# A change to a kernel

A Trainium2 kernel in raw Bass. Each change is traced through the code before it is run; then its result is given, and at the end why.

## The inputs

From the reference program:

~~~python
D_MODEL = 1024
BATCH = 1
SEQ = 1024
DEPTH = 2
DEC_BATCH = 1
DEC_SEQ = 32
PAST_LEN = 512
CHUNK = 64
ROPE_THETA = 10000.0
EPS = 1e-6
NEG_BIG = -1e30
LB_FLOOR = 1e-20
H_A = 6
DA = 32
DV_A = 64
H_B = 5
D_B = 64
H_I = 4
D_I = 64
TOPK_MAX = 256
H_C = 5
DK_C = 64
DV_C = 64
MIX = H_A * DV_A + H_B * D_B + H_C * DV_C
D_FF = 2816
CONV_W = 3
QB_A = 128
QB_B = CHUNK
IN_SIZES = (H_A * 2 * DA, H_A * 2 * DA, H_A * DV_A,
            H_B * D_B, H_B * D_B, H_B * D_B,
            H_I * D_I, D_I, H_I,
            H_C * DK_C, H_C * DK_C, H_C * DV_C, H_C * DV_C)
W_IN = int(sum(IN_SIZES))
IN_OFFSETS = tuple(int(o) for o in np.cumsum(IN_SIZES)[:-1])
kernel_name = "hymba_style_diff_dsa_hgrn2_streaming_step"
F32 = jnp.float32
_drawn_inputs = setup_inputs
def setup_inputs(seed: int = 0) -> dict:
    key = jax.random.key(seed)
    ks = jax.random.split(key, 25)
    def nrm(k, shape, scale):
        return scale * jax.random.normal(k, shape, F32)
    return {
        "x_prompt": nrm(ks[0], (BATCH, SEQ, D_MODEL), 1.0),
        "x_sample": nrm(ks[1], (DEC_BATCH, DEC_SEQ, D_MODEL), 1.0),
        "cache_a_k": nrm(ks[2], (DEPTH, DEC_BATCH, PAST_LEN, H_A, 2 * DA), 1.0),
        "cache_a_v": nrm(ks[3], (DEPTH, DEC_BATCH, PAST_LEN, H_A, DV_A), 1.0),
        "cache_b_k": nrm(ks[4], (DEPTH, DEC_BATCH, PAST_LEN, H_B, D_B), 1.0),
        "cache_b_v": nrm(ks[5], (DEPTH, DEC_BATCH, PAST_LEN, H_B, D_B), 1.0),
        "cache_b_kidx": nrm(ks[6], (DEPTH, DEC_BATCH, PAST_LEN, D_I), 1.0),
        "state_c": nrm(ks[7], (DEPTH, DEC_BATCH, H_C, DK_C, DV_C), 0.3),
        "state_ffn_conv": nrm(ks[8], (DEPTH, DEC_BATCH, CONV_W - 1, D_FF), 1.0),
        "norm1": 1.0 + nrm(ks[9], (DEPTH, D_MODEL), 0.02),
        "w_in": nrm(ks[10], (DEPTH, D_MODEL, W_IN), D_MODEL ** -0.5),
        "lam_q1": nrm(ks[11], (DEPTH, DA), 0.1),
        "lam_k1": nrm(ks[12], (DEPTH, DA), 0.1),
        "lam_q2": nrm(ks[13], (DEPTH, DA), 0.1),
        "lam_k2": nrm(ks[14], (DEPTH, DA), 0.1),
        "a_norm": 1.0 + nrm(ks[15], (DEPTH, DV_A), 0.02),
        "c_lower": nrm(ks[16], (DEPTH, H_C * DK_C), 0.1),
        "c_norm": 1.0 + nrm(ks[17], (DEPTH, DV_C), 0.02),
        "w_out": nrm(ks[18], (DEPTH, MIX, D_MODEL), 0.5 * MIX ** -0.5),
        "norm2": 1.0 + nrm(ks[19], (DEPTH, D_MODEL), 0.02),
        "ffn_up": nrm(ks[20], (DEPTH, D_MODEL, 2 * D_FF), D_MODEL ** -0.5),
        "ffn_conv_w": nrm(ks[21], (DEPTH, CONV_W, D_FF), CONV_W ** -0.5),
        "ffn_conv_b": nrm(ks[22], (DEPTH, D_FF), 0.01),
        "ffn_down": nrm(ks[23], (DEPTH, D_FF, D_MODEL), 0.5 * D_FF ** -0.5),
        "final_norm": 1.0 + nrm(ks[24], (D_MODEL,), 0.02),
    }
def setup_inputs(seed=0):
    import zlib
    import numpy as np
    out = dict(_drawn_inputs(seed))
    spreads = {}
    factors = {'state_c': 3.891,
     'lam_q2': 3.852,
     'lam_k2': 5.946,
     'a_norm': 7.896,
     'c_norm': 24.656,
     'norm2': 2.79,
     'ffn_conv_b': 8.0,
     'final_norm': 8.109,
     'cache_b_k': 2.905}
    for name, (base, spread) in spreads.items():
        noise = np.random.default_rng([zlib.crc32(name.encode()), seed]).standard_normal(out[name].shape)
        drawn = base * np.exp(spread * noise) if base else spread * noise
        out[name] = jnp.asarray(drawn.astype(out[name].dtype))
    for name, factor in factors.items():
        out[name] = (out[name] * factor).astype(out[name].dtype)
    return out
~~~

## The kernel

This version passes the check below. Parts that the changes do not touch are left out, as marked.

~~~python
import concourse.bass as bass
from concourse import mybir
from contextlib import ExitStack
F32 = mybir.dt.float32
ALU = mybir.AluOpType
ACT = mybir.ActivationFunctionType
AX = mybir.AxisListType.X
P = 128
L, DM, TP, TS, PAST = 2, 1024, 1024, 32, 512
T = TP + TS
NJ, JW = 3, 352
KD = DM // P
HA, HB, HC, HI, D = 6, 5, 5, 4, 64
DFF = 2816
NF = DFF // P
NT = TP // P
# ... lines 17 to 19 left out
TOP_P, TOP_S = 256, (PAST + TS) // 4
# ... lines 21 to 25 left out
UNITS = [(i * P, P, (i + 1) * P) for i in range(NT)] + [(TP, TS, PAST + TS)]
NU = len(UNITS)
KEY0 = [0] * NT + [TP]
VT0 = [0] * NT + [NT]
GROUPS = [[list(range(a, min(a + 4, -(-nk // P)))) for a in range(0, -(-nk // P), 4)] for _, _, nk in UNITS]
GEND = [sum(len(g) for g in GROUPS[:i + 1]) for i in range(NU)]
NG = GEND[-1]
BOFF = [sum(u[2] for u in UNITS[:i]) for i in range(NU)]
NBIAS = sum(u[2] for u in UNITS)
# ... lines 35 to 38 left out
class Signal:
    every = []
    def __init__(self, ctx, nc, name, per=1):
        self.sem, self.per = ctx.enter_context(nc.semaphore(name)), per
        Signal.every.append(self)
    def at(self, n, k=None):
        return (n + 3) * self.per if k is None else (n + 2) * self.per + k
class Chain:
    def __init__(self, eng, sem, base=0):
        self.eng, self.sem, self.base, self.n = eng, sem, base, 0
# ... lines 49 to 65 left out
def build(nc, io):
    ctx = ExitStack()
    Signal.every = []
    with ctx:
        made = []
        def sb(c, name, shape):
            made.append(name)
            again = made.count(name) - 1
            return c.enter_context(nc.sbuf_tensor(name + str(again) * bool(again), shape, F32))
        def sem(name):
            return ctx.enter_context(nc.semaphore(name))
        def sig(name, per=1):
            return Signal(ctx, nc, name, per)
        ident = sb(ctx, "ident", [P, P])
# ... lines 80 to 93 left out
        PS = ctx.enter_context(nc.psum_tensor("PS", [P, 8, 512], F32))
        projT, projN = io["projT"], io["projN"]
        s_const, s_x = sem("s_const"), sem("s_x")
        HOLD[:] = [sem("waits_passed")]
        s_chain_setup, s_lowexp = sem("s_chain_setup"), sem("s_lowexp")
        s_par, s_lam, s_lamexp, s_chain_lam = sem("s_par"), sem("s_lam"), sem("s_lamexp"), sem("s_chain_lam")
        norm_sq, norm_used, norm_sum = sig("norm_sq", 8), sig("norm_used", 8), sig("norm_sum", 3)
        norm_root, norm_inv, norm_step = sig("norm_root"), sig("norm_inv"), sem("norm_step")
        pw_in = [sig("pw_in0", 16 * 10), sig("pw_in1", 16 * 9)]
        pt_mm, pt_ev = sig("pt_mm", 3), sig("pt_ev", 3)
        pt_swap, pt_sin, pt_cos, pt_sum = sig("pt_swap", 3), sig("pt_sin", 3), sig("pt_cos"), sig("pt_sum")
        pt_out = [sig("pt_out0", 16), sig("pt_out1", 16)]
        rope_in = sem("rope_in")
        pn_in = [sig("pn_in0", 16), sig("pn_in1", 16)]
        pn_mm, pn_ev = sig("pn_mm", 9), sig("pn_ev", 9)
        pn_out = [sig("pn_out0", 32), sig("pn_out1", 32)]
        ix_in, ix_dots, ix_relu, ix_acc = sem("ix_in"), sig("ix_dots", 28), sig("ix_relu", 28), sig("ix_acc", 28)
        ix_step, ix_pick = sem("ix_step"), sem("ix_pick")
        att = {}
        for g, maps in (("a", 2), ("b", 1)):
            att[g] = dict(
# ... lines 115 to 121 stand in the diff
        c_att, c_attd, c_attc = sig("c_att", NU), sig("c_attd", NU), sig("c_attc", NU)
        c_o, c_su, c_s, c_tail = sig("c_o", NU), sig("c_su", NU), sig("c_s", NU), sig("c_tail")
        c_out = [sig("c_out0", 16), sig("c_out1", 16)]
        c_abs, c_dstep = sem("c_abs"), sem("c_dstep")
        mg_in, mg_sq, mg_ss, mg_root, mg_silu = sem("mg_in"), sem("mg_sq"), sem("mg_ss"), sem("mg_root"), sem("mg_silu")
        mg_step, mg_cat, mg_tr, mg_ev = sem("mg_step"), sem("mg_cat"), sig("mg_tr", 18), sig("mg_ev", 18)
        sig_add = {}
        for g in ("wo", "wd"):
            sig_add[g] = dict(inn=[sig(f"{g}_in0", 16), sig(f"{g}_in1", 16)], mm=sig(f"{g}_mm", 3), add=sig(f"{g}_add", 3))
        up_in = [sig("up_in0", 16), sig("up_in1", 16)]
        up_a, up_g, up_ev, up_conv = sig("up_a", 3), sig("up_g", 3), sig("up_ev", 3), sig("up_conv")
        up_silu, up_mul, up_step, up_zero = sig("up_silu"), sig("up_mul", 3), sem("up_step"), sem("up_zero")
        up_tail = sem("up_tail")
        s_y, s_yout = sem("s_y"), sem("s_yout")
        with nc.Block() as block:
            consts = [(ident, "ident"), (ones, "ones"), (swapA, "swapA"), (swapB, "swapB"), (lmask, "lmask"),
                      (bmask, "bmask"), (fgain, "fgain"), (clow, "clow")]
            @block.sync
            def _(sp):
                for t, name in consts:
# ... lines 142 to 151 left out
            def _(act):
                act.wait_ge(s_chain_setup, 3)
                nc.scalar.activation(lower[:], lower[:], ACT.Exp).then_inc(s_lowexp, 1)
            @block.vector
            def _(dve):
# ... lines 157 to 161 left out
                step(nc.vector.tensor_tensor(lower[:], clow[:], mx.unsqueeze(1).to_broadcast([D, L, HC]), ALU.subtract))
                dve.wait_ge(s_lowexp, 1)
                step(nc.vector.tensor_tensor(sm, lower[:, 0, :], lower[:, 1, :], ALU.add))
                step(nc.vector.reciprocal(mx, sm))
                step(nc.vector.tensor_tensor(lbf[:], lower[:], mx.unsqueeze(1).to_broadcast([D, L, HC]), ALU.mult))
                step(nc.vector.tensor_tensor(lower[:, 0, :], lbf[:, 0, :], lbf[:, 0, :], ALU.subtract))
                step(nc.vector.tensor_tensor(sm, lbf[:, 0, :], lbf[:, 1, :], ALU.add))
                step(nc.vector.tensor_tensor(lower[:, 1, :], sm, lbf[:, 0, :], ALU.subtract))
                step(nc.vector.tensor_scalar(omlb[:], lower[:], -1.0, 1.0, ALU.mult, ALU.add))
                step(nc.vector.tensor_scalar(lbf[:], lower[:], 1e-20, None, ALU.max))
        def rms_norm(n, gain, dst, extra=None):
            with ExitStack() as c:
                sq = sb(c, "sq", [P, 2, T])
                inv = sb(c, "inv", [P, T])
                with nc.Block() as block:
                    @block.scalar
                    def _(act):
# ... lines 179 to 182 left out
                        nc.scalar.activation(inv[:].rearrange("p (j w) -> p j w", j=NJ), PS[:, 0:NJ, 0:JW], ACT.Sqrt,
                                             bias=epst[:], scale=1.0 / DM).then_inc(norm_root.sem, 1)
                    @block.tensor
                    def _(pe):
                        for k in range(KD):
                            pe.wait_ge(norm_sq.sem, norm_sq.at(n, k + 1))
                            for j in range(NJ):
                                mm = nc.tensor.matmul(PS[:, j, 0:JW], ones[:], sq[:, k % 2, cols(j)],
# ... lines 191 to 197 left out
                    def _(dve):
                        dve.wait_ge(norm_root.sem, norm_root.at(n))
                        nc.vector.reciprocal(inv[:], inv[:]).then_inc(norm_inv.sem, 1)
                        dve.wait_ge(norm_inv.sem, norm_inv.at(n))
                        for k in range(KD):
                            nc.vector.scalar_tensor_tensor(dst[:, k, :], xT[:, k, :], gain[:, k:k + 1], inv[:],
                                                           ALU.mult, ALU.mult).then_inc(norm_step, 1)
                    if extra:
                        extra(block)
        def load_params(l):
            with nc.Block() as block:
                @block.sync
                def _(sp):
                    sp.dma_start(par[:], io["params"][bass.ds(l, 1)].rearrange("o p c -> p (o c)")).then_inc(s_par, 16)
# ... lines 212 to 214 left out
                def _(act):
                    act.wait_ge(s_lam, l + 1)
                    nc.scalar.activation(par[:, P_LAM:P_LAM + 2], par[:, P_LAM:P_LAM + 2], ACT.Exp).then_inc(s_lamexp, 1)
                @block.vector
                def _(dve):
# ... lines 220 to 223 left out
                    step(nc.vector.tensor_tensor(par[:, P_LAM:P_LAM + 32], lam[:, 0, 0, :], lam[:, 0, 1, :], ALU.mult))
                    step(nc.vector.tensor_tensor(par[:, P_LAM + 32:P_LAM + 64], lam[:, 1, 0, :], lam[:, 1, 1, :], ALU.mult))
# ... lines 226 to 231 left out
        def project_features(l, xn):
            with ExitStack() as c:
# ... lines 234 to 238 left out
                with nc.Block() as block:
# ... lines 240 to 293 left out
                    def _(dve):
                        dve.wait_ge(rope_in, l * 64 + 64)
                        hold(dve)
                        def rope(n, s, k, t, swap, rows):
                            N, R = l * NPT + n, l * 14 + n
                            dve.wait_ge(pt_out[s].sem, pt_out[s].at(l * (10 - s) + k - 1))
                            for j in range(NJ):
                                dve.wait_ge(pt_swap.sem, pt_swap.at(R, j + 1))
                                nc.vector.tensor_tensor(out[:rows, s, cols(j)], PS[:rows, 6 + j % 2, 0:JW],
                                                        tab[:rows, t + 1, cols(j)], ALU.mult).then_inc(pt_sin.sem, 1)
# ... lines 304 to 327 left out
        def project_tokens(l, xn):
            with ExitStack() as c:
                w = sb(c, "nw", [P, 2, KD, CW])
                out = sb(c, "nout", [P, 2, NT + 1, CW])
                with nc.Block() as block:
# ... lines 333 to 341 left out
                    def _(pe):
                        def chunk(n, s, k):
                            N = l * NC4 + n
                            pe.wait_ge(pn_in[s].sem, pn_in[s].at(l * 2 + k))
                            for i in range(NU):
                                q0, nq, _ = UNITS[i]
# ... lines 348 to 354 left out
                    def _(act):
                        def evac(n, s, k):
# ... lines 357 to 367 left out
                            act.dma_start(rows[:, TP:T, :].rearrange("a p c -> p (a c)"),
                                           out[:TS, s, NT, :]).then_inc(pn_out[s].sem, 16)
# ... lines 370 to 373 left out
        def index_scores(l, bias):
# ... lines 375 to 377 left out
            with ExitStack() as c:
# ... lines 379 to 381 left out
                rl = sb(c, "rl", [P, 2, TP])
                work = sb(c, "work", [P, TP])
                top = sb(c, "top", [P, 8])
                nload = 6
                with nc.Block() as block:
                    @block.sync
                    def _(sp):
                        pt = projT[bass.ds(l, 1)]
                        pn = projN[bass.ds(l, 1), :, C_IW:C_IW + HI]
                        for dst, src in (
                                (iq[:], pt[:, R_IQ:R_IQ + HI * D, :].rearrange("a (h p) t -> p (a h) t", p=D)),
                                (ik[:, 0:TP], pt[:, R_IK:R_IK + D, 0:TP].rearrange("a p t -> p (a t)")),
                                (ik[:, TP + PAST:], pt[:, R_IK:R_IK + D, TP:T].rearrange("a p t -> p (a t)")),
                                (ik[:, TP:TP + PAST], io["kidx"][bass.ds(l, 1)].rearrange("a p t -> p (a t)")),
                                (iw[:, 0:NT, :], pn[:, 0:TP, :].rearrange("a (i p) c -> p (a i) c", p=P)),
                                (iw[:TS, NT, :], pn[:, TP:T, :].rearrange("a p c -> p (a c)"))):
                            sp.dma_start(dst, src).then_inc(ix_in, 16)
# ... lines 399 to 401 left out
                    def _(pe):
                        pe.wait_ge(ix_in, (l + 1) * 16 * nload)
                        for y, i in enumerate(units):
                            q0, nq, nk = UNITS[i]
                            for h in range(HI):
                                pe.wait_ge(ix_relu.sem, ix_relu.at(l, 4 * y + h - 1))
                                hold(pe)
                                for a in range(0, nk, 512):
                                    b = min(nk, a + 512)
                                    mm = nc.tensor.matmul(PS[:nq, 2 * (h % 2) + a // 512, 0:b - a], iq[:, h, q0:q0 + nq],
# ... lines 412 to 414 left out
                    def _(act):
                        for y, i in enumerate(units):
                            q0, nq, nk = UNITS[i]
                            for h in range(HI):
                                act.wait_ge(ix_dots.sem, ix_dots.at(l, 4 * y + h + 1))
                                act.wait_ge(ix_acc.sem, ix_acc.at(l, 4 * y + h - 1))
                                src = PS[:nq, 2 * (h % 2):2 * (h % 2) + 2, :].rearrange("p b w -> p (b w)")[:, 0:nk]
                                nc.scalar.activation(rl[:nq, h % 2, 0:nk], src, ACT.Relu, scale=D ** -0.5)\
                                    .then_inc(ix_relu.sem, 1)
                    @block.vector
                    def _(dve):
# ... lines 426 to 428 left out
                        nc.vector.tensor_scalar(iw[:, 0:NT, :], iw[:, 0:NT, :], HI ** -0.5, None, ALU.mult)
                        step(nc.vector.tensor_scalar(iw[:TS, NT, :], iw[:TS, NT, :], HI ** -0.5, None, ALU.mult))
                        for i in range(2):
                            step(nc.vector.memset(bias[:, BOFF[i]:BOFF[i + 1]], 0.0))
                            nc.vector.memset(bias[0:64, BOFF[i + 1] - 64:BOFF[i + 1]], 8 * NEG)
                        done = 0
                        for y, i in enumerate(units):
                            q0, nq, nk = UNITS[i]
                            wk = work[:nq, 0:nk]
                            for h in range(HI):
                                dve.wait_ge(ix_relu.sem, ix_relu.at(l, 4 * y + h + 1))
                                if h == 0:
                                    nc.vector.tensor_scalar(wk, rl[:nq, 0, 0:nk], iw[:nq, i, 0:1], None, ALU.mult)\
                                        .then_inc(ix_acc.sem, 1)
                                else:
                                    dve.wait_ge(ix_acc.sem, ix_acc.at(l, 4 * y + h))
                                    nc.vector.scalar_tensor_tensor(wk, rl[:nq, h % 2, 0:nk], iw[:nq, i, h:h + 1], wk,
                                                                   ALU.mult, ALU.add).then_inc(ix_acc.sem, 1)
                            dve.wait_ge(ix_acc.sem, ix_acc.at(l, 4 * y + 4))
                            if i < NT:
                                step(nc.vector.memset(work[0:64, nk - 64:nk], NEG))
# ... lines 450 to 453 left out
                                nc.vector.match_replace(wk, top[:nq, :], wk, SENTINEL).then_inc(ix_pick, 1)
                                dve.wait_ge(ix_pick, base + 2)
                                hold(dve)
                            r = rounds[y]
                            hold(dve)
                            with dve.Fori(0, r // 4) as it:
                                for z in range(4):
                                    pick(it * 8 + l * total + (done + 2 * z))
                            for z in range(r // 4 * 4, r):
                                pick(l * total + done + 2 * z)
                            done += 2 * r
                            step(nc.vector.tensor_scalar(bias[:nq, BOFF[i]:BOFF[i] + nk], wk, SENTINEL, 8 * NEG,
                                                         ALU.not_equal, ALU.mult))
                        assert step.n == isteps
                        hold(dve)
        def attention(l, g, heads, maps, cat, col0, bias=None):
            S = att[g]
            hw = D // maps
            scale = hw ** -0.5
# ... lines 473 to 485 stand in the diff
                ngm = sb(c, f"{g}ngm", [P, NU, maps])
                sums = sb(c, f"{g}sums", [P, NU, maps])
                rs = sb(c, f"{g}rs", [P, NU, maps])
                def bank(i, m):
                    return 2 * (m if maps == 2 else i % 2)
                def scores_of(i, m):
                    b = bank(i, m)
                    return PS[:UNITS[i][1], b:b + 2, :].rearrange("p b w -> p (b w)")[:, 0:UNITS[i][2]]
                with nc.Block() as block:
                    @block.sync
                    def _(sp):
                        def load(h, s, k):
                            n = l * heads + h
                            sp.wait_ge(S["pv"].sem, S["pv"].at(n - 2))
                            pt_ = projT[bass.ds(l, 1)]
                            pn = projN[bass.ds(l, 1), :, bass.ds(h * D + cv, D)]
                            rows = lambda r: pt_[:, bass.ds(h * D + r, D), :].rearrange("a p t -> p (a t)")
                            for dst, src in (
                                    (q[:, s, :], rows(rq)),
                                    (kb[:, s, 0:TP], rows(rk)[:, 0:TP]),
                                    (kb[:, s, TP + PAST:], rows(rk)[:, TP:T]),
                                    (kb[:, s, TP:TP + PAST], io[g + "k"][bass.ds(l, 1), bass.ds(h, 1)].rearrange("a b p t -> p (a b t)")),
                                    (v[:, s, 0:NT, :], pn[:, 0:TP, :].rearrange("a (i p) c -> p (a i) c", p=P)),
                                    (v[:, s, NT:NT + 4, :], io[g + "v"][bass.ds(l, 1), bass.ds(h, 1)].rearrange("a b p i c -> p (a b i) c")),
                                    (v[:TS, s, NT + 4, :], pn[:, TP:T, :].rearrange("a p c -> p (a c)"))):
                                sp.dma_start(dst, src).then_inc(S["inn"][s].sem, 16)
                        in_pairs(sp, 0, heads, load)
                    @block.tensor
                    def _(pe):
                        def head(h, s, k):
                            n = l * heads + h
                            pe.wait_ge(S["inn"][s].sem, S["inn"][s].at(l * ((heads + 1 - s) // 2) + k))
                            def score(i):
                                q0, nq, nk = UNITS[i]
                                for m in range(maps):
                                    if maps == 2:
                                        pe.wait_ge(S["exp"].sem, S["exp"].at(n, 2 * i + m - 1))
                                    else:
                                        pe.wait_ge(S["negmax"].sem, S["negmax"].at(n, done_before[i]))
                                    hold(pe)
                                    r = slice(hw * m, hw * (m + 1))
                                    for a in range(0, nk, 512):
                                        b = min(nk, a + 512)
                                        mm = nc.tensor.matmul(PS[:nq, bank(i, m) + a // 512, 0:b - a], q[r, s, q0:q0 + nq],
                                                              kb[r, s, KEY0[i] + a:KEY0[i] + b], start=True, stop=True)
                                    mm.then_inc(S["scores"].sem, 1)
                            def turn(i):
                                q0, nq, nk = UNITS[i]
                                pe.wait_ge(S["comb" if g == "a" else "exp"].sem, S["comb" if g == "a" else "exp"].at(n, i + 1))
                                g0 = GEND[i] - len(GROUPS[i])
                                for z, grp in enumerate(GROUPS[i]):
                                    pe.wait_ge(S["ptc"].sem, S["ptc"].at(n, g0 + z - 1))
                                    hold(pe)
# ... lines 539 to 562 stand in the diff
                        def head(h, s, k):
                            n = l * heads + h
                            def expo(i):
                                q0, nq, nk = UNITS[i]
                                for m in range(maps):
# ... lines 568 to 575 stand in the diff
                                q0, nq, nk = UNITS[i]
                                g0 = GEND[i] - len(GROUPS[i])
                                act.wait_ge(S["pv"].sem, S["pv"].at(n, done_before[i]))
                                for z, grp in enumerate(GROUPS[i]):
                                    act.wait_ge(S["tr"].sem, S["tr"].at(n, g0 + z + 1))
                                    kw = min(P, nk - grp[0] * P)
# ... lines 582 to 592 stand in the diff
                        def head(h, s, k):
                            n = l * heads + h
                            step = Chain(dve, S["step"], n * steps)
                            def maxima(i):
                                q0, nq, nk = UNITS[i]
                                for m in range(maps):
                                    dve.wait_ge(S["scores"].sem, S["scores"].at(n, maps * i + m + 1))
                                    if g == "a":
                                        sc = scores_of(i, m)
                                        if i < NT:
                                            b = bank(i, m) * 512 + nk - 64
                                            step(nc.vector.memset(PS[0:64, b // 512, b % 512:b % 512 + 64], NEG))
                                        step(nc.vector.tensor_reduce(mx[:nq, i, m:m + 1], sc, AX, ALU.max))
                                        nc.vector.tensor_scalar(ngm[:nq, i, m:m + 1], mx[:nq, i, m:m + 1], -scale, None, ALU.mult)\
                                            .then_inc(S["negmax"].sem, 1)
                                    else:
# ... lines 609 to 615 stand in the diff
                            def combine(i):
                                q0, nq, nk = UNITS[i]
# ... lines 618 to 649 stand in the diff
            with ExitStack() as c:
                zq = sb(c, "zq", [D, 2, T])
                zf = sb(c, "zf", [D, 2, T])
                v = sb(c, "cv", [P, 2, NU, D])
                s0 = sb(c, "s0", [D, 2, D])
                sout = sb(c, "sout", [D, 2, 2, D])
                eq = sb(c, "eq", [D, T])
                ef = sb(c, "ef", [D, T])
                sg = sb(c, "sg", [D, T])
                x2 = sb(c, "x2", [D, T])
                kk_ = sb(c, "ck", [D, T])
                b = sb(c, "cb", [D, T])
                e = sb(c, "ce", [D, 2, T])
                qL = sb(c, "qL", [D, 7, T])
                kL = sb(c, "kL", [D, 7, T])
                qe = sb(c, "qe", [D, T])
                kd = sb(c, "kd", [D, T])
                ebl = sb(c, "ebl", [D, NU])
                lc = sb(c, "lc", [D, 2, HC])
                lh = sb(c, "lh", [D, 2])
# ... lines 670 to 673 left out
                at_ = sb(c, "at", [P, 2, P])
# ... lines 675 to 677 left out
                def span(item):
                    return TP if item in (2, 3) else T
                with nc.Block() as block:
                    @block.sync
                    def _(sp):
                        def load(h, s, k):
# ... lines 684 to 686 left out
                            pt_ = projT[bass.ds(l, 1)]
                            pn = projN[bass.ds(l, 1), :, bass.ds(h * D + C_CI, D)]
                            rows = lambda r: pt_[:, bass.ds(h * D + r, D), :].rearrange("a p t -> p (a t)")
                            for dst, src in (
                                    (zq[:, s, :], rows(R_CQ)), (zf[:, s, :], rows(R_CF)),
                                    (v[:, s, 0:NT, :], pn[:, 0:TP, :].rearrange("a (i p) c -> p (a i) c", p=P)),
                                    (v[:TS, s, NT, :], pn[:, TP:T, :].rearrange("a p c -> p (a c)")),
                                    (s0[:, s, :], io["s0"][bass.ds(l, 1), bass.ds(h, 1)].rearrange("a b p c -> p (a b c)"))):
                                sp.dma_start(dst, src).then_inc(c_in[s].sem, 16)
                        in_pairs(sp, 0, HC, load)
                    @block.scalar
                    def _(act):
                        def head(h, s, k):
# ... lines 700 to 702 left out
                            nc.scalar.activation(eq[:], zq[:, s, :], ACT.Exp, scale=-1.0).then_inc(c_gate.sem, 1)
                            act.wait_ge(c_km.sem, c_km.at(n - 1))
                            nc.scalar.activation(ef[:], zf[:, s, :], ACT.Exp, scale=-1.0).then_inc(c_gate.sem, 1)
# ... lines 706 to 710 left out
                            nc.scalar.activation(ebl[:, 0:NT], b[:, 0:TP].rearrange("p (i w) -> p i w", w=P)[:, :, P - 1], ACT.Exp)
                            nc.scalar.activation(ebl[:, NT:NU], b[:, T - 1:T], ACT.Exp).then_inc(c_last.sem, 1)
                            for item in range(10):
# ... lines 714 to 716 left out
                                if item == 0:
                                    act.wait_ge(c_km.sem, c_km.at(n - 1))
                                    nc.scalar.activation(buf, b[:], ACT.Exp).then_inc(c_e.sem, 1)
                                elif item in (1, 8, 9):
                                    nc.scalar.activation(buf, buf, ACT.Exp).then_inc(c_e.sem, 1)
                                else:
                                    nc.scalar.activation(buf, buf, ACT.Abs).then_inc(c_abs, 1)
                                    act.wait_ge(c_abs, n * 6 + (item - 1))
                                    nc.scalar.activation(buf, buf, ACT.Exp, scale=-1.0).then_inc(c_e.sem, 1)
                            for t in range(NU):
# ... lines 727 to 729 left out
                                w = UNITS[t][1]
                                src = PS[:, t % 2, :]
                                if t < NT:
                                    nc.scalar.activation(at_[0:64, t % 2, 64:128], src[0:64, 0:64], ACT.Copy)
                                    nc.scalar.activation(at_[0:32, t % 2, 32:64], src[0:32, 64:96], ACT.Copy)
                                    nc.scalar.activation(at_[64:96, t % 2, 96:128], src[64:96, 64:96], ACT.Copy)
                                nc.scalar.activation(kdT[:w, t % 2, :], PS[:w, 2 + t % 2, 0:D], ACT.Copy).then_inc(c_attc.sem, 1)
                            act.wait_ge(c_s.sem, c_s.at(n))
                            act.dma_start(io["stateC"][bass.ds(l, 1), bass.ds(h, 1)].rearrange("a b p m c -> p (a b m) c"),
# ... lines 739 to 744 left out
                    def _(pool):
                        def head(h, s, k):
                            n = l * HC + h
                            pool.wait_ge(c_inv.sem, c_inv.at(n))
                            nc.gpsimd.tensor_tensor(eq[:], zq[:, s, :], eq[:], ALU.mult).then_inc(c_q.sem, 1)
# ... lines 750 to 752 left out
                            for item in range(10):
# ... lines 754 to 757 left out
                                dst = qe[:] if item == 0 else qL[:, item - 2, 0:w]
                                nc.gpsimd.tensor_tensor(dst, eq[:, 0:w], e[:, item % 2, 0:w], ALU.mult).then_inc(c_qm.sem, 1)
                        in_pairs(pool, 0, HC, head)
                    @block.vector
                    def _(dve):
# ... lines 763 to 765 left out
                        def head(h, s, k):
# ... lines 767 to 771 left out
                            nc.vector.reciprocal(eq[:], eq[:]).then_inc(c_inv.sem, 1)
# ... lines 773 to 781 left out
                            for t in range(NU):
                                q0, w, _ = UNITS[t]
# ... lines 784 to 807 left out
                            def kmul(item):
# ... lines 809 to 812 left out
                                dst = kd[:] if item == 1 else kL[:, min(item, 8) - 2, 0:w]
                                nc.vector.tensor_tensor(dst, kk_[:, 0:w], e[:, item % 2, 0:w], ALU.mult).then_inc(c_km.sem, 1)
# ... lines 815 to 822 left out
                            for t in range(NU):
# ... lines 824 to 838 left out
                                src = st[:, t % 2, :] if t < NT else s0[:, s, :]
                                dst = st[:, (t + 1) % 2, :] if t < NT - 1 else sout[:, s, t - NT + 1, :]
                                nc.vector.scalar_tensor_tensor(dst, src, ebl[:, t:t + 1], PS[:D, 6 + t % 2, 0:D],
                                                               ALU.mult, ALU.add).then_inc(c_s.sem, 1)
                            dve.wait_ge(c_o.sem, c_o.at(n))
                            oc = cat[:, :, bass.ds(h * D + col0, D)]
                            nc.vector.tensor_copy(oc[:, 0:NT, :], PS[:, 4, :].rearrange("p (i d) -> p i d", d=D))
                            nc.vector.tensor_copy(oc[:TS, NT, :], PS[:TS, 5, 0:D]).then_inc(c_tail.sem, 1)
# ... lines 847 to 849 left out
                    def _(pe):
                        def head(h, s, k):
# ... lines 852 to 855 left out
                            def products(t):
                                q0, w, _ = UNITS[t]
# ... lines 858 to 869 left out
                                nc.tensor.transpose(PS[:w, 2 + t % 2, 0:D], kd[:, q0:q0 + w], ident[:D, :D]).then_inc(c_att.sem, 1)
                            def outputs(t):
                                q0, w, _ = UNITS[t]
# ... lines 873 to 883 left out
                                dst = PS[:, 4, t * D:(t + 1) * D] if t < NT else PS[:TS, 5, 0:D]
# ... lines 885 to 894 left out
        def merge(l, cat, catT):
            with ExitStack() as c:
# ... lines 897 to 900 left out
                with nc.Block() as block:
                    @block.sync
                    def _(sp):
                        pn = projN[bass.ds(l, 1), :, C_CG:C_CG + HC * D]
                        sp.dma_start(cg[:, 0:NT, :], pn[:, 0:TP, :].rearrange("a (i p) c -> p (a i) c", p=P)).then_inc(mg_in, 16)
                        sp.dma_start(cg[:TS, NT, :], pn[:, TP:T, :].rearrange("a p c -> p (a c)")).then_inc(mg_in, 16)
# ... lines 907 to 909 left out
                    def _(act):
                        for g, nh, c0, pg in groups:
# ... lines 912 to 914 left out
                            nc.scalar.activation(sq[:TS, NT, 0:nh * D], cat[:TS, NT, c0:c0 + nh * D], ACT.Square).then_inc(mg_sq, 1)
# ... lines 916 to 922 left out
                        nc.scalar.activation(cg[:TS, NT, :], cg[:TS, NT, :], ACT.Silu).then_inc(mg_silu, 1)
                        for i in range(NU):
                            w = UNITS[i][1]
                            for z in range(2):
                                g = 2 * i + z
                                act.wait_ge(mg_tr.sem, mg_tr.at(l, g + 1))
                                src = PS[:, g % 8, :].rearrange("p (k w) -> p k w", w=P)[:, :, 0:w]
# ... lines 930 to 932 left out
                    def _(dve):
                        msteps = 6 + 3 * NU
                        step = Chain(dve, mg_step, l * msteps)
                        for g, nh, c0, pg in groups:
# ... lines 937 to 939 left out
                            nc.vector.tensor_reduce(ss[:TS, g, NT, 0:nh], sqh[:TS, NT], AX, ALU.add).then_inc(mg_ss, 1)
# ... lines 941 to 961 left out
                    def _(pe):
                        for i in range(NU):
                            q0, w, _ = UNITS[i]
# ... lines 965 to 974 left out
        def project_add(l, g, kt, src):
            S = sig_add[g]
            with ExitStack() as c:
                w = sb(c, g, [P, 2, kt, P])
                with nc.Block() as block:
                    @block.sync
                    def _(sp):
                        def load(n, s, k):
                            sp.wait_ge(S["mm"].sem, S["mm"].at(l * KD + n - 2))
                            sp.dma_start(w[:, s, :, :], io[g][bass.ds(l, 1), bass.ds(n, 1)]
                                         .rearrange("a b p (k c) -> p (a b k) c", c=P)).then_inc(S["inn"][s].sem, 16)
                        in_pairs(sp, 0, KD, load)
                    @block.tensor
                    def _(pe):
                        def tile(n, s, k):
                            N = l * KD + n
                            pe.wait_ge(S["inn"][s].sem, S["inn"][s].at(l * (KD // 2) + k))
                            for j in range(NJ):
                                pe.wait_ge(S["add"].sem, S["add"].at(N - 2, j + 1))
# ... lines 994 to 996 left out
                                mm.then_inc(S["mm"].sem, 1)
                        in_pairs(pe, 0, KD, tile)
                    @block.vector
                    def _(dve):
                        def tile(n, s, k):
                            N = l * KD + n
                            for j in range(NJ):
                                dve.wait_ge(S["mm"].sem, S["mm"].at(N, j + 1))
                                x = xT[:, bass.ds(n, 1), cols(j)].rearrange("p a t -> p (a t)")
                                nc.vector.tensor_tensor(x, PS[:, 3 * s + j, 0:JW], x, ALU.add).then_inc(S["add"].sem, 1)
                        in_pairs(dve, 0, KD, tile)
        def ffn_up(l, xn, hT):
            AW = T + 4
            CVW = AW - 2
            with ExitStack() as c:
# ... lines 1012 to 1015 left out
                tail = sb(c, "utail", [P, NF, 4])
                pieces = {0: [(0, 2, JW)], 1: [(JW, JW + 2, JW)],
                          2: [(2 * JW, 2 * JW + 2, TP - 2 * JW), (TP, TP + 4, TS)]}
                with nc.Block() as block:
                    @block.sync
                    def _(sp):
# ... lines 1022 to 1027 left out
                        sp.dma_start(io["tails"][bass.ds(l, 1)].rearrange("a p f c -> p (a f) c"), tail[:]).then_inc(up_tail, 16)
# ... lines 1029 to 1057 left out
                    def _(dve):
# ... lines 1059 to 1062 left out
                        def tile(n, s, k):
# ... lines 1064 to 1073 left out
                            nc.vector.scalar_tensor_tensor(cv[:, s, :], a[:, s, 0:AW - 2], cw[:, s, 0:1], cv[:, s, :],
                                                           ALU.mult, ALU.add).then_inc(up_conv.sem, 1)
# ... lines 1076 to 1084 left out
        with nc.Fori(0, L) as l:
# ... lines 1086 to 1091 left out
            with ExitStack() as c:
                cat = sb(c, "cat", [P, NU, DM])
                with ExitStack() as cb_:
                    bias = sb(cb_, "bias", [P, NBIAS])
# ... lines 1096 to 1116 left out
def kernel(**inputs):
# ... lines 1118 to 1137 left out
    def table(width):
        inv = (10000.0 ** (-np.arange(0, width, 2, dtype=np.float32).astype(np.float64) / width)).astype(np.float32)
# ... lines 1140 to 1181 left out
    def group(t0, t1, m):
        rows = lambda r0, h: pT[:, r0:r0 + h * D, t0:t1].reshape(L, h, D, t1 - t0).transpose(0, 3, 1, 2)[:, None]
        vals = lambda c0, h: pN[:, t0:t1, c0:c0 + h * D].reshape(L, 1, t1 - t0, h, D)
        tail = tl[:, :, :, 2 * m:2 * m + 2].transpose(0, 3, 2, 1).reshape(L, 1, 2, DFF)
# ... lines 1186 to 1188 left out
~~~

## The check

Each version is built for the chip and then run in the instruction-level simulator with its race detector on. The run must end, and the outputs must be finite and agree with the reference within bounds. A version can fail by a data race, a semaphore race, a deadlock, NaN or inf, wrong values, a read of memory that it has not written, or a refusal by the build. The simulator fills memory that was never written with NaN and refuses most reads of bytes that still belong to an earlier tile.

## Change 1, to the kernel above

~~~diff
--- before.py
+++ after.py
@@ -115,7 +115,7 @@
                 inn=[sig(f"{g}_in0", 16 * 7), sig(f"{g}_in1", 16 * 7)], scores=sig(f"{g}_scores", NU * maps),
                 negmax=sig(f"{g}_negmax", NU * maps), exp=sig(f"{g}_exp", NU * maps),
                 comb=sig(f"{g}_comb", NU), tr=sig(f"{g}_tr", NG), ptc=sig(f"{g}_ptc", NG),
-                pv=sig(f"{g}_pv", NU), tail=sig(f"{g}_tail"), step=sem(f"{g}_step"))
+                pv=sig(f"{g}_pv", NU), inv=sig(f"{g}_inv", NU), out=sig(f"{g}_out", NU), step=sem(f"{g}_step"))
         c_in = [sig("c_in0", 16 * 5), sig("c_in1", 16 * 5)]
         c_gate, c_inv, c_q, c_x, c_ln = sig("c_gate", 2), sig("c_inv"), sig("c_q"), sig("c_x"), sig("c_ln")
         c_d, c_e, c_qm, c_km, c_last = sig("c_d", 10), sig("c_e", 10), sig("c_qm", 8), sig("c_km", 8), sig("c_last")
@@ -473,13 +473,15 @@
             rq, rk, cv = (R_AQ, R_AK, C_AV) if g == "a" else (R_BQ, R_BK, C_BV)
             prev = {0: 0, 1: -1}
             done_before = [prev.get(i, i - 1) for i in range(NU)]
-            gdone = [0, GEND[7] - NG] + [GEND[i - 2] for i in range(2, NU)]
-            steps = 2 * NT + 2 * NU + 3 * NU if g == "a" else NU + 2
+            wb = 2 if g == "a" else 3
+            last_in_slot = [i - wb if i >= wb else max(z for z in range(NU) if z % wb == i) - NU for i in range(NU)]
+            gdone = [GEND[z] if z >= 0 else GEND[z + NU] - NG for z in last_in_slot]
+            steps = 2 * NT + 2 * NU + 3 * NU if g == "a" else NU
             with ExitStack() as c:
                 q = sb(c, f"{g}q", [D, 2, T])
                 kb = sb(c, f"{g}k", [D, 2, T + PAST])
                 v = sb(c, f"{g}v", [P, 2, NT + 5, D])
-                pm = sb(c, f"{g}p", [P, 2, maps, TP])
+                pm = sb(c, f"{g}p", [P, wb, maps, TP])
                 cb = sb(c, f"{g}c", [P, 2, TP]) if g == "a" else pm[:, :, 0, :]
                 pt = sb(c, f"{g}pt", [P, 2, NT, P])
                 mx = sb(c, f"{g}mx", [P, NU, maps])
@@ -539,24 +541,23 @@
                                     for kt in grp:
                                         kw = min(P, nk - kt * P)
                                         mm = nc.tensor.transpose(PS[:kw, 4 + (g0 + z) % 2, (kt % 4) * P:(kt % 4) * P + nq],
-                                                                 cb[:nq, i % 2, kt * P:kt * P + kw], ident[:nq, :nq])
+                                                                 cb[:nq, i % wb, kt * P:kt * P + kw], ident[:nq, :nq])
                                     mm.then_inc(S["tr"].sem, 1)
                                 pe.wait_ge(S["ptc"].sem, S["ptc"].at(n, GEND[i]))
-                                if i == 0:
-                                    pe.wait_ge(S["tail"].sem, S["tail"].at(n - 1))
+                                pe.wait_ge(S["out"].sem, S["out"].at(n, done_before[i]))
                                 hold(pe)
                                 last = -(-nk // P) - 1
-                                dst = PS[:nq, 6, i * D:(i + 1) * D] if i < NT else PS[:nq, 7, 0:D]
+                                dst = PS[:nq, 6 + i % 2, 0:D]
                                 for kt in range(last + 1):
                                     kw = min(P, nk - kt * P)
                                     mm = nc.tensor.matmul(dst, pt[:kw, i % 2, kt, 0:nq], v[:kw, s, VT0[i] + kt, :],
                                                           start=(kt == 0), stop=(kt == last))
                                 mm.then_inc(S["pv"].sem, 1)
-                            score(0)
-                            for i in range(1, NU):
-                                score(i)
-                                turn(i - 1)
-                            turn(NU - 1)
+                            for i in range(NU + 2):
+                                if i < NU:
+                                    score(i)
+                                if i >= 2:
+                                    turn(i - 2)
                         in_pairs(pe, 0, heads, head)
                     @block.scalar
                     def _(act):
@@ -568,8 +569,10 @@
                                     act.wait_ge(S["negmax"].sem, S["negmax"].at(n, maps * i + m + 1))
                                     if maps == 2:
                                         act.wait_ge(S["comb"].sem, S["comb"].at(n, done_before[i]))
-                                    src = scores_of(i, m) if maps == 2 else pm[:nq, i % 2, 0, 0:nk]
-                                    nc.scalar.activation(pm[:nq, i % 2, m, 0:nk], src, ACT.Exp, bias=ngm[:nq, i, m:m + 1],
+                                    else:
+                                        act.wait_ge(S["inv"].sem, S["inv"].at(n - 1, i + 1))
+                                    src = scores_of(i, m) if maps == 2 else pm[:nq, i % wb, 0, 0:nk]
+                                    nc.scalar.activation(pm[:nq, i % wb, m, 0:nk], src, ACT.Exp, bias=ngm[:nq, i, m:m + 1],
                                                          scale=scale if maps == 2 else 1.0,
                                                          accum_out=sums[:nq, i, m:m + 1]).then_inc(S["exp"].sem, 1)
                             def copies(i):
@@ -582,11 +585,23 @@
                                     src = PS[:kw, 4 + (g0 + z) % 2, 0:len(grp) * P].rearrange("p (t w) -> p t w", w=P)
                                     nc.scalar.activation(pt[:kw, i % 2, grp[0]:grp[-1] + 1, 0:nq], src[:, :, 0:nq], ACT.Copy)\
                                         .then_inc(S["ptc"].sem, 1)
-                            expo(0)
-                            for i in range(1, NU):
-                                expo(i)
-                                copies(i - 1)
-                            copies(NU - 1)
+                            def output(i):
+                                q0, nq, nk = UNITS[i]
+                                act.wait_ge(S["pv"].sem, S["pv"].at(n, i + 1))
+                                o = PS[:nq, 6 + i % 2, 0:D]
+                                by = 1.0
+                                if g == "b":
+                                    act.wait_ge(S["inv"].sem, S["inv"].at(n, i + 1))
+                                    by = rs[:nq, i, 0:1]
+                                nc.scalar.activation(cat[:nq, i, bass.ds(h * D + col0, D)], o, ACT.Copy, scale=by)\
+                                    .then_inc(S["out"].sem, 1)
+                            for i in range(NU + 3):
+                                if i < NU:
+                                    expo(i)
+                                if 2 <= i < NU + 2:
+                                    copies(i - 2)
+                                if i >= 3:
+                                    output(i - 3)
                         in_pairs(act, 0, heads, head)
                     @block.vector
                     def _(dve):
@@ -609,7 +624,7 @@
                                         dve.wait_ge(S["tr"].sem, S["tr"].at(n, gdone[i]))
                                         hold(dve)
                                         step(nc.vector.tensor_tensor_reduce(
-                                            out=pm[:nq, i % 2, 0, 0:nk], in0=scores_of(i, 0), in1=bias[:nq, BOFF[i]:BOFF[i] + nk],
+                                            out=pm[:nq, i % wb, 0, 0:nk], in0=scores_of(i, 0), in1=bias[:nq, BOFF[i]:BOFF[i] + nk],
                                             scale=scale, scalar=-3.4e38, op0=ALU.add, op1=ALU.max, accum_out=mx[:nq, i, 0:1]))
                                         nc.vector.tensor_scalar(ngm[:nq, i, 0:1], mx[:nq, i, 0:1], -1.0, None, ALU.mult)\
                                             .then_inc(S["negmax"].sem, 1)
@@ -618,32 +633,23 @@
                                 dve.wait_ge(S["exp"].sem, S["exp"].at(n, 2 * i + 2))
                                 step(nc.vector.reciprocal(rs[:nq, i, :], sums[:nq, i, :]))
                                 step(nc.vector.tensor_tensor(rs[:nq, i, 1:2], rs[:nq, i, 1:2], neglam[:nq, :], ALU.mult))
-                                step(nc.vector.tensor_scalar(pm[:nq, i % 2, 1, 0:nk], pm[:nq, i % 2, 1, 0:nk], rs[:nq, i, 1:2],
+                                step(nc.vector.tensor_scalar(pm[:nq, i % wb, 1, 0:nk], pm[:nq, i % wb, 1, 0:nk], rs[:nq, i, 1:2],
                                                              None, ALU.mult))
                                 dve.wait_ge(S["tr"].sem, S["tr"].at(n, gdone[i]))
-                                nc.vector.scalar_tensor_tensor(cb[:nq, i % 2, 0:nk], pm[:nq, i % 2, 0, 0:nk], rs[:nq, i, 0:1],
-                                                               pm[:nq, i % 2, 1, 0:nk], ALU.mult, ALU.add)\
+                                nc.vector.scalar_tensor_tensor(cb[:nq, i % wb, 0:nk], pm[:nq, i % wb, 0, 0:nk], rs[:nq, i, 0:1],
+                                                               pm[:nq, i % wb, 1, 0:nk], ALU.mult, ALU.add)\
                                     .then_inc(S["comb"].sem, 1)
+                            def invert(i):
+                                q0, nq, nk = UNITS[i]
+                                dve.wait_ge(S["exp"].sem, S["exp"].at(n, i + 1))
+                                dve.wait_ge(S["out"].sem, S["out"].at(n - 1, i + 1))
+                                nc.vector.reciprocal(rs[:nq, i, :], sums[:nq, i, :]).then_inc(S["inv"].sem, 1)
+                            finish = combine if g == "a" else invert
                             maxima(0)
                             for i in range(1, NU):
                                 maxima(i)
-                                if g == "a":
-                                    combine(i - 1)
-                            if g == "a":
-                                combine(NU - 1)
-                            dve.wait_ge(S["pv"].sem, S["pv"].at(n))
-                            o = PS[:, 6, :].rearrange("p (i d) -> p i d", d=D)
-                            oc = cat[:, :, bass.ds(h * D + col0, D)]
-                            if g == "a":
-                                nc.vector.tensor_copy(oc[:, 0:NT, :], o)
-                                nc.vector.tensor_copy(oc[:TS, NT, :], PS[:TS, 7, 0:D]).then_inc(S["tail"].sem, 1)
-                            else:
-                                dve.wait_ge(S["exp"].sem, S["exp"].at(n))
-                                step(nc.vector.reciprocal(rs[:, 0:NT, 0], sums[:, 0:NT, 0]))
-                                step(nc.vector.reciprocal(rs[:TS, NT, :], sums[:TS, NT, :]))
-                                nc.vector.tensor_tensor(oc[:, 0:NT, :], o, rs[:, 0:NT, :].to_broadcast([P, NT, D]), ALU.mult)
-                                nc.vector.tensor_scalar(oc[:TS, NT, :], PS[:TS, 7, 0:D], rs[:TS, NT, :], None, ALU.mult)\
-                                    .then_inc(S["tail"].sem, 1)
+                                finish(i - 1)
+                            finish(NU - 1)
                             assert step.n == steps
                         in_pairs(dve, 0, heads, head)
         def hgrn(l, cat, col0):
~~~

### Trace

1. Hunks in order.
 - Signals: `tail` goes; `inv` and `out` arrive, each with per=NU=9.
 - Constants: `wb` is 2 for a and 3 for b, `gdone` is recomputed, b's `steps` falls from 11 to 9, and `pm` has `wb` slots.
 - PE: `cb` is indexed `i % wb`, pv goes to bank `6 + i % 2`, an `out` wait replaces the `tail` wait, and `turn` lags `score` by two.
 - ACT: b's `expo` waits on `inv`; a new `output(i)` copies PSUM to `cat`; copies lag by two and outputs by three.
 - DVE: the slot index becomes `i % wb`, `invert` is new, and the tail evacuation is removed.

2. Numbers. The units have nk = 128, 256, ..., 1024, 544. Groups per unit are 1,1,1,1,2,2,2,2,2, so GEND = 1,2,3,4,6,8,10,12,14 and NG = 14. `done_before` = 0,-1,1,2,...,7. `at(n,k)` is (n+2)*per+k, so heads run continuously over the layers.

3. Is the new `gdone` right? For a, slots 0 and 1 were last used by units 8 and 7 of the previous head: GEND[8]-14 = 0 and GEND[7]-14 = -2, then GEND[i-2], as before. For b with three slots, unit 0 follows unit 6 (10-14 = -4), unit 1 follows unit 7 (-2), unit 2 follows unit 8 (0), and unit 3 follows unit 0 (1). Each value is exactly the transpose count that frees the slot.

4. Every `pm` access in b. `maxima` writes `pm[:nq, i % wb, 0, 0:nk]` after the `tr` wait. `expo` rewrites it in place after `negmax`. `turn` reads `cb[:nq, i % wb, ...]` after `exp.at(n, i + 1)`, and `cb` is `pm[:, :, 0, :]`. All indices use the same `wb`, so no stale `% 2` remains. `pt` keeps two slots: `copies(i)` waits `pv.at(n, done_before[i])`, which is pv of unit i-2, or of units 8 and 7 at the head change.

5. Chain counts. In b, `maxima` takes one step per unit and `invert` takes none, so 9 steps match `steps = NU`. In a, 16 memsets, 18 reductions and 27 combine steps make 61, and 2*8+2*9+3*9 = 61. The assert holds and the base n*steps stays aligned.

6. Could pv overwrite a bank that ACT still reads? `pe.wait_ge(S["out"].sem, S["out"].at(n, done_before[i]))`: unit 2 waits for one output (unit 0, bank 6), and unit 8 for seven (unit 6). At a head change unit 0 waits for all nine, so unit 8's bank 6 is free; unit 1 waits for all but one, so unit 7's bank 7 is free. The reverse direction is `act.wait_ge(S["pv"].sem, S["pv"].at(n, i + 1))`. The Trainium skill makes PSUM collisions a matter of bank and quadrant; here pv(i) can only overlap output(i-1), in the other bank. `start=(kt == 0)` clears bits in a bank with no other open group.

7. Does the two-unit lag deadlock in a, which still has only two work slots? PE runs score 0,1,2, turn 0, score 3, turn 1. Score 2 needs exp of unit 1. Turn 0 needs comb 1, and DVE runs maxima 0, maxima 1, combine 0, maxima 2. `copies(0)` stands after `expo(2)`, which needs negmax of unit 2 and comb 1; score 2 was issued before turn 0, so both arrive. Combine 2 needs tr of unit 0, which turn 0 supplies.

8. A middle trip for a: turn(5) comes after score(7). Its pv needs `copies(5)`, behind `expo(7)`, which needs comb 6 (combine 5) and maxima 7. Combine 5 needs tr of unit 3. `out` 4 means output(3), in ACT trip 6, after copies(4). All precede. Within turn(5), group 6 waits ptc 5, group 7 waits ptc 6, and copies(4) and copies(5) supply them.

9. The last trips: PE trip 10 is turn(8). ACT trip 10 does copies(8) and then output(7); trip 11 does output(8). Ranges `2 <= i < NU + 2` and `i < NU + 3` give each unit exactly once.

10. Deadlock in b? maxima(3) needs tr of unit 0, and score(3) follows turn(0) anyway. Turn 0 needs copies(0), after expo(2), after maxima(2), whose `tr` target is the previous head's total. `score(i)` needs negmax of unit i-2. In the middle, maxima(7) needs tr of unit 4, transposed in PE trip 6, before score(7). No cycle.

11. `sums` and `rs` in b, with `tail` gone. Can `expo` of the next head overwrite `sums[i]` before the reciprocal? `act.wait_ge(S["inv"].sem, S["inv"].at(n - 1, i + 1))` covers it. Can `invert` overwrite `rs[i]` while the old output reads it? `S["out"].at(n - 1, i + 1)` covers it. `output` waits `inv.at(n, i + 1)` before using `by`. On the first head those previous-head targets are 10 to 18, below the offset 2*9 that every Signal target assumes; the preload is in left-out lines, and `Signal.every` registers the new names too. In a, `inv` has no waiter.

12. `ngm[i]` across heads: DVE writes it after scores of the new head, and PE issued those after the old head's turns, which waited for all exps (b) or combs after them (a). Ordered. In a, `sums` reuse is held by `comb.at(n, done_before[i])`.

13. Operands. `activation(cat..., o, ACT.Copy, scale=by)`: PSUM in, SBUF out, fp32, and the Trainium skill allows a per-partition pointer scale on ACTIVATE. Start partitions are 0. `h` comes from ACT's own `in_pairs` loop. The reciprocals and copies cover `:nq` only, so unit 8 touches 32 rows, all written.

14. The removed block held DVE waits on `pv` and `exp`; `output` and `invert` take them over. Loads still wait for the whole head's `pv`, so `v`, `q` and `kb` are safe. `cat` columns are distinct per head and group. Space: b's `pm` grows by 4096 bytes to 12288, below the 16384 plus 8192 of a's `pm` and `cb`; the total cannot be formed from the printed lines.

15. Weighing. The riskiest new access is ACT's read of `rs` and bank `6 + i % 2`, closed by the `pv` and `inv` waits on one side and PE's and DVE's `out` waits on the other. No fault follows from the printed lines; what remains is the builder's treatment of Copy with a pointer scale. A pass is forecast.

Verdict before the run: it passes the check (chance of passing: 88 in 100).

### Result

The version passed the check.

## Why change 1 passed

A near version failed with a data race:

~~~text
PsumBankConflict: PSUM bank conflict (core 0): PE WRITE(PS) and the earlier Activation READ(PS) both use PSUM bank 6, partitions 0-31, and nothing orders them: the earlier instruction is Activation instruction #166 and engine PE is only synchronized with Activation instructions through #165.
Prior Instruction I-4401 : ACT Activation out=[dt.float32@cat_set:R[Activation_tmp_4399][[9216, 128], [1, 64]]] in=[dt.float32@PS_set+3072:[[4096, 128], [1, 64]], 0, dt.float32@brs_set:[[9, 128], [1, 1]], 0] func=ActivationFunctionType.Copy  update:S[b_out]++1
[cut]
~~~

From that version to this one:

~~~diff
--- before.py
+++ after.py
@@ -545,8 +545,8 @@
                                     mm.then_inc(S["tr"].sem, 1)
                                 pe.wait_ge(S["ptc"].sem, S["ptc"].at(n, GEND[i]))
-                                pe.wait_ge(S["out"].sem, S["out"].at(n - 1, i + 1))
+                                pe.wait_ge(S["out"].sem, S["out"].at(n, done_before[i]))
                                 hold(pe)
                                 last = -(-nk // P) - 1
-                                dst = PS[:nq, 6, i * D:(i + 1) * D] if i < NT else PS[:nq, 7, 0:D]
+                                dst = PS[:nq, 6 + i % 2, 0:D]
                                 for kt in range(last + 1):
                                     kw = min(P, nk - kt * P)
@@ -589,5 +589,5 @@
                                 q0, nq, nk = UNITS[i]
                                 act.wait_ge(S["pv"].sem, S["pv"].at(n, i + 1))
-                                o = PS[:nq, 6, i * D:(i + 1) * D] if i < NT else PS[:nq, 7, 0:D]
+                                o = PS[:nq, 6 + i % 2, 0:D]
                                 by = 1.0
                                 if g == "b":
~~~

The easiest place to break was PSUM bank 6, once ACT's `output(i)` began to read each unit while PE goes on to the next unit's product. Two lines keep it right: `dst = PS[:nq, 6 + i % 2, 0:D]` puts neighbouring units in different banks, and `pe.wait_ge(S["out"].sem, S["out"].at(n, done_before[i]))` makes unit i wait for output(i-2), the last reader of its bank.

The near version lacked both. Units 0 to 7 shared bank 6 in separate columns, and `out.at(n - 1, i + 1)` waited only for the previous head. The message's ACT read starts at `PS_set+3072` = 6*512, which there is unit 0's `output`. The PE write is not named in full; it is likely unit 1's product. Unit 1's turn waits for ptc 2, which copies(1) supplies, and copies(1) stands directly before output(0) on ACT. That fits "only synchronized with Activation instructions through #165" against read #166.

The rule comes from the message and agrees with the Trainium skill: disjoint columns do not help, since PE and ACT may not use one bank and quadrant at once. The original kernel shared bank 6 too, but DVE read it only after `pv.at(n)`, and PE waited for `tail.at(n - 1)` before unit 0.

On a chip. No chip run of this version is shown, and a pass in the simulator leaves that open.

The trace in hindsight. Step 6 decided it: it ran `done_before` for units 0, 1, 2 and 8 and left only output(i-1), in the other bank, beside pv(i).

Two slips, neither bearing on the result. Step 8, "copies(4) and copies(5) supply them": ptc counts 5 and 6 both come from copies(4) (groups 4 and 5); copies(5) supplies 7 and 8, which the later wait for ptc 8 uses. Step 11, "below the offset 2*9": the targets are 10 to 18, and unit 8's equals 18.

Step 11 rested on the left-out preload, and step 14 could not form the space total; the pass settles both for build and simulator. It also settles step 15's doubt about Copy with a pointer scale, which the near version's message prints as a built instruction.

To carry over. When a PSUM evacuation moves from once per head to once per unit on another engine, check that the wait guarding each unit's matmul write counts the last reader of the bank it writes, at the head change too; disjoint columns of one bank are not enough.
